# A change to a kernel

A Trainium2 kernel in raw Bass. Each change is traced through the code before it is run; then its result is given, and at the end why.

## The inputs

From the reference program:

~~~python
D_MODEL = 1024
BATCH = 1
SEQ = 512
DEPTH = 2
DEC_BATCH = 1
DEC_SEQ = 32
PAST_LEN = 512
CHUNK = 64
N_MIXERS = 2
N_GLA = (DEPTH + 1) // 2
N_DIFF = DEPTH // 2
GLA_HEADS = 4
GLA_DK = D_MODEL // 2 // GLA_HEADS
GLA_DV = D_MODEL // GLA_HEADS
GLA_RANK = 16
GLA_TAU = 16.0
GLA_IN = 2 * GLA_HEADS * GLA_DK + 2 * GLA_HEADS * GLA_DV + GLA_RANK
DIFF_HEADS = D_MODEL // 128
DIFF_HD = 64
DIFF_DV = 2 * DIFF_HD
DIFF_IN = DIFF_HEADS * (4 * DIFF_HD + DIFF_DV)
Q_BLOCK = 128
D_FF = 2816
CONV_W = 3
EPS = 1e-6
kernel_name = 'hybrid_gla_diffattn_convffn_stream_step'
~~~

The reference program's inputs, by name, type and shape:

~~~text
x_prompt: float32 [1, 512, 1024]
x_sample: float32 [1, 32, 1024]
state_gla: float32 [1, 1, 4, 128, 256]
cache_diff_k: float32 [1, 1, 512, 8, 2, 64]
cache_diff_v: float32 [1, 1, 512, 8, 128]
state_ffn_conv: float32 [2, 1, 2, 5632]
c_prompt: float32 [1, 1024]
c_sample: float32 [1, 1024]
norm_mix: float32 [2, 1024]
norm_ffn: float32 [2, 1024]
w_ada: float32 [2, 1024, 6144]
b_ada: float32 [2, 6144]
gla_w_in: float32 [1, 1024, 3088]
gla_w_alpha: float32 [1, 16, 512]
gla_b_alpha: float32 [1, 512]
gla_norm: float32 [1, 256]
gla_w_out: float32 [1, 1024, 1024]
diff_w_in: float32 [1, 1024, 3072]
diff_q_norm: float32 [1, 64]
diff_k_norm: float32 [1, 64]
diff_lambda: float32 [1, 4, 64]
diff_norm: float32 [1, 128]
diff_w_out: float32 [1, 1024, 1024]
ffn_w_in: float32 [2, 1024, 5632]
ffn_conv_w: float32 [2, 3, 5632]
ffn_conv_b: float32 [2, 5632]
ffn_w_out: float32 [2, 2816, 1024]
~~~

## The kernel

This version passes the check below. Parts that the changes do not touch are left out, as marked.

~~~python
import math
from contextlib import ExitStack
import concourse.bass as bass
from concourse import mybir
F32 = mybir.dt.float32
F32R = mybir.dt.float32r
BF16 = mybir.dt.bfloat16
U32 = mybir.dt.uint32
ALU = mybir.AluOpType
ACT = mybir.ActivationFunctionType
AX_X = mybir.AxisListType.X
P = 128
# ... lines 13 to 15 left out
BLOCK_COLS = 256
class Steps:
    def __init__(self, eng, sem):
        self.eng, self.sem, self.n, self.at = eng, sem, 0, 0
# ... lines 20 to 29 left out
def hybrid_stream_step(nc, A, O):
    D = A["x_prompt"].shape[2]
    TP, TS = A["x_prompt"].shape[1], A["x_sample"].shape[1]
    T = TP + TS
    KT = D // P
# ... lines 35 to 37 left out
    HALF = T // 2
    PB = TP - HALF
    GH, DK, DV = A["state_gla"].shape[2:]
    RANK = A["gla_w_alpha"].shape[1]
    NQ, NV = GH * DK, GH * DV
    DEPTH, _, FF2 = A["ffn_w_in"].shape
    FF = FF2 // 2
    FT = FF // P
    PAST = A["cache_diff_k"].shape[2]
    NPAST = PAST // P
    DH, _, HD = A["cache_diff_k"].shape[3:]
# ... lines 49 to 51 left out
    W = T + 2
    CH = [6, 6, 6, FT - 18]
    CMAX = max(CH)
    WB = KT * BLOCK_COLS
    ADA_TILES = 6 * KT
    assert T % 4 == 0 and DK == P and EV == P and sum(CH) == FT and all(c % 2 == 0 for c in CH)
    order = [("ada0", 8), ("qk", 4), ("v", 4), ("r", 4), ("gout", 4)]
    ffn_order = [("up", 0), ("up", 1), ("down", 0), ("up", 2), ("down", 1), ("up", 3), ("down", 2), ("down", 3)]
    nblk = lambda kind, c: CH[c] if kind == "up" else D // BLOCK_COLS
    order += [((0, k, c), nblk(k, c)) for k, c in ffn_order]
    order += [("dq", 4), ("dk", 4), ("dv", 4), ("dout", 4)]
    order += [((1, k, c), nblk(k, c)) for k, c in ffn_order]
    BASE, n = {}, 0
    for name, k in order:
        BASE[name] = n
        n += k
    NBLOCKS = n
    ride, n = {}, 0
    RIDES = ["qk", "v", "r", "gout", (0, "up", 0), (0, "up", 1), (0, "up", 3), "dq", "dk"]
    for name in RIDES:
        ride[name] = n
# ... lines 73 to 85 stand in the diff
        if name in READ_BY_ACT:
            a += k
        else:
            dd += k
        ff += max(1, k // 2)
    ROWS, n = {}, 0
    for name in ["v", "r", "dq", "dk", "dv"]:
# ... lines 93 to 96 left out
    with ctx:
        def sb(name, shape, dt=F32, c=ctx):
            return c.enter_context(nc.sbuf_tensor(name, shape, dt))
        def sem(name):
            return ctx.enter_context(nc.semaphore(name))
        ps = ctx.enter_context(nc.psum_tensor("ps", [P, 8, 512], F32))
        bank = lambda b: ps[:, b, :]
        xT = sb("xT", [P, KT, T])
        h_hi = sb("h_hi", [P, KT, T], F32R)
        h_lo = sb("h_lo", [P, KT, T], F32R)
# ... lines 107 to 113 left out
        ones = sb("ones", [P, P])
# ... lines 115 to 117 left out
        eps = sb("eps", [P, 1])
# ... lines 119 to 133 left out
        x_rows = sb("x_rows", [P, NR, D], c=pro)
# ... lines 135 to 137 left out
        sq = sb("sq", [P, 2, T], c=nrm)
        rstd = sb("rstd", [P, T], c=nrm)
        nrm.close()
        g = ExitStack()
        qk = sb("qk", [P, 2 * GH, T], c=g)
        v_r = sb("v_r", [P, NR, NV], c=g)
        r_r = sb("r_r", [P, NR, NV], c=g)
        alT = sb("alT", [RANK + 1, T], c=g)
# ... lines 146 to 162 left out
        act_hi = sb("act_hi", [P, 2, CMAX, W], F32R, c=f)
        act_lo = sb("act_lo", [P, 2, CMAX, W], F32R, c=f)
        up = sb("up", [P, 2, W + 2], c=f)
        cv1 = sb("cv1", [P, 2, W], c=f)
        cv = sb("cv", [P, 2, 2, W], c=f)
        f.close()
        d = ExitStack()
        q_r = sb("q_r", [P, NR, D], c=d)
        k_r = sb("k_r", [P, NR, D], c=d)
        vd_r = sb("vd_r", [P, NR, D], c=d)
# ... lines 173 to 179 left out
        qT = sb("qT", [P, T], c=d)
        kT = sb("kT", [P, T], c=d)
# ... lines 182 to 195 left out
        y_rows = sb("y_rows", [P, 2, D], c=e)
# ... lines 197 to 204 left out
        w_used = sem("w_used")
# ... lines 206 to 211 left out
        tile_done = sem("tile_done")
        tile_read_a = sem("tile_read_a")
        tile_read_d = sem("tile_read_d")
# ... lines 215 to 218 left out
        turned = sem("turned")
        turned_out = sem("turned_out")
        c_hi_ok = sem("c_hi_ok")
        c_st_ok = sem("c_st_ok")
# ... lines 223 to 228 stand in the diff
        h_ok = sem("h_ok")
        mod_ok = sem("mod_ok")
        up_ok = sem("up_ok")
        conv_ok = sem("conv_ok")
# ... lines 233 to 251 left out
        dif_w = A["diff_w_in"][0].rearrange("(k p) e -> p k e", p=P)
# ... lines 253 to 255 left out
        blk = lambda t, s, kt=KT: t[:, s, 0:kt * BLOCK_COLS].rearrange("p (k c) -> p k c", k=kt)
        ablk = lambda t: t[:, :].rearrange("p (k c) -> p k c", k=KT // 2)
        slot = lambda t, h, n=HALF, m=P: ps[0:m, 2 * (t % 2) + h, 0:n]
        def shared_ride(name, l=None):
            r = ride.get(name)
            if r is None:
# ... lines 262 to 265 left out
        def _(sp):
# ... lines 267 to 280 left out
            def load(n0, i, src, kt=KT):
                for j in range(2):
                    n = n0 + 2 * i + j
                    if not (isinstance(i, int) and n < 2):
                        sp.wait_ge(w_lo_ok, n - 1)
                    sp.dma_start(blk(w_raw, j, kt), src(i, j)).then_inc(w_in[j], 16)
            def phase(name, src, kt=KT, peel=False):
                pairs = dict(order)[name] // 2
                if peel:
                    load(BASE[name], 0, src, kt)
                with sp.Fori(1 if peel else 0, pairs) as i:
                    load(BASE[name], i, src, kt)
            col = lambda w, c0: (lambda i, j: w[:, :, bass.ds(c0 + (2 * i + j) * BLOCK_COLS, BLOCK_COLS)])
            phase("ada0", col(ada_w[0], 0), peel=True)
            phase("qk", col(gla_w, 0))
            sp.wait_ge(x_loaded, KT - 1)
# ... lines 297 to 300 left out
            phase("v", col(gla_w, 2 * NQ))
            phase("r", col(gla_w, 2 * NQ + NV))
            phase("gout", col(gla_o, 0))
            def ffn_loads(l):
                for kind, c in ffn_order:
                    c0 = sum(CH[:c])
                    if kind == "up":
                        phase((l, kind, c), lambda i, j, c0=c0: ffn_i[l][:, :, bass.ds(j * FF + (c0 + 2 * i) * P, BLOCK_COLS)])
# ... lines 309 to 321 stand in the diff
            sp.wait_ge(rows_free, ROWS["dv"] + 4 * NR + 2)
            ov = [O[6][0, 0].rearrange("t h e -> t (h e)"), O[7][0, 0].rearrange("t h e -> t (h e)")]
            sp.dma_start(ov[0].rearrange("(r p) e -> p r e", p=P), vd_r[:, 0:NPR, :]).then_inc(v_out, 16)
            sp.dma_start(ov[1], vd_r[0:TS, NPR, :]).then_inc(v_out, 16)
# ... lines 326 to 331 left out
            with sp.Fori(0, DH) as h:
# ... lines 333 to 339 left out
            load(BASE["dout"], 1, col(dif_o, 0))
# ... lines 341 to 352 left out
        def _(pool):
            pool.memset(ident[:, :], 0.0).then_inc(ident_zero, 1)
            pool.memset(ones[:, :], 1.0).then_inc(ident_zero, 1)
# ... lines 356 to 361 left out
            pool.memset(eps[:, :], EPS).then_inc(consts, 1)
# ... lines 363 to 371 left out
            def ada_loads(name):
                l, b0 = shared_ride(name)
                def pair(i):
                    for j in range(2):
                        for half in range(2):
                            a = 2 * (ride[name] + 2 * i + j) + half
                            if not (isinstance(i, int) and a < 1):
                                pool.wait_ge(a_lo_ok, a)
                            pool.dma_start(ablk(a_raw), ada_w[l][:, half * KT // 2:(half + 1) * KT // 2,
                                                                 bass.ds((b0 + 2 * i + j) * BLOCK_COLS, BLOCK_COLS)]).then_inc(a_in, 16)
                if ride[name] == 0:
                    pair(0)
                with pool.Fori(1 if ride[name] == 0 else 0, dict(order)[name] // 2) as i:
                    pair(i)
            for name in ("qk", "v", "r"):
# ... lines 387 to 399 left out
            with pool.Fori(0, DH) as h:
# ... lines 401 to 411 left out
        def _(pe):
# ... lines 413 to 419 left out
            h_parts = lambda t, k: [t[:, k, 0:HALF], t[:, k, HALF:T]]
            def rider(name, i, j, half):
                if name in ride:
                    a = ride[name] + 2 * i + j
                    pe.wait_ge(a_lo_ok, 2 * a + half + 1)
                    if half == 0:
                        pe.wait_ge(ada_free, a + 8)
                    out = ps[0:32, 7, 0:BLOCK_COLS]
                    for k in range(KT // 2):
                        c = c_st[:, half * KT // 2 + k, :]
                        pe.matmul(out, c, ablk(a_hi)[:, k, :], start=(half == 0 and k == 0), stop=False)
                        ins = pe.matmul(out, c, ablk(a_lo)[:, k, :], start=False, stop=(half == 1 and k == KT // 2 - 1))
                    ins.then_inc(ada_done, 1)
            def before(name):
                if READ_A[name] > 1:
# ... lines 435 to 460 stand in the diff
                            n = ROWS[name] + 2 * NR * i + NR * j + r
                            pe.wait_ge(rows_free, n + 1)
# ... lines 463 to 468 stand in the diff
                                pe.matmul(out, hh, wl, start=False, stop=False)
                                ins = pe.matmul(out, hl, wh, start=False, stop=(k == KT - 1))
# ... lines 471 to 484 stand in the diff
            for v, m in enumerate(sizes):
                ins = pe.transpose(ps[:, v // 4, (v % 4) * P:(v % 4) * P + m], vec_rows[0:m, v, :], ident[0:m, 0:m])
            ins.then_inc(turned, 1)
            pe.wait_ge(const_in, 32)
            for k in range(KT):
                if k >= 2:
                    pe.wait_ge(x_loaded, k - 1)
                for r in range(NPR):
# ... lines 493 to 498 stand in the diff
                for j in range(2):
                    n = 2 * i + j
                    pe.wait_ge(w_lo_ok, n + 1)
                    if not (isinstance(n, int) and n < 1):
# ... lines 503 to 505 left out
                        pe.matmul(out, c_st[:, k, :], blk(w_hi, j)[:, k, :], start=(k == 0), stop=False)
                        ins = pe.matmul(out, c_st[:, k, :], blk(w_lo, j)[:, k, :], start=False, stop=(k == KT - 1))
                    ins.then_inc(w_used, 1)
# ... lines 509 to 520 stand in the diff
            for k in range(KT):
                ins = products([slot(t, 0, m=RANK), slot(t, 1, m=RANK)], aw_hi[:, k, :], aw_lo[:, k, :],
                               h_parts(h_hi, k), h_parts(h_lo, k), k == 0, k == KT - 1)
            ins.then_inc(tile_done, 1)
            pe.wait_ge(x_loaded, KT - 1)
            rows("v")
            rows("r")
            before("gout")
            pe.wait_ge(rows_free, ROWS["dq"] + 2)
            for r, (c0, m) in enumerate(RT):
# ... lines 531 to 571 left out
                                        S[:, (s0 + c) % 3, h, :], start=False, stop=(c == nch - 1), skip_group_check=True)
                ins.then_inc(L["o_ok"], 1)
                pe.wait_ge(L["on_ok"], r + 1)
                for k in range(KT):
# ... lines 576 to 602 stand in the diff
            pe.sem_inc(L["a_turned"], 1)
            with pe.Fori(0, DH) as h:
                pe.wait_ge(L["qn_gained"], h + 1)
                pe.wait_ge(L["kc_in"], 16 * h + 16)
# ... lines 607 to 617 left out
                def scores(r):
# ... lines 619 to 624 left out
                    for c in range(2):
# ... lines 626 to 632 left out
                        else:
                            pe.matmul(ps[0:m, b + c, 0:PAST], q, kcT[s, :], start=True, stop=True)
                            ins = pe.matmul(ps[0:m, 3 - c, 0:TS], q, kT[s, TP:T], start=True, stop=True)
                    ins.then_inc(L["sc_ok"], 1)
                scores(0)
                for r, (c0, m) in enumerate(RT):
# ... lines 639 to 656 left out
                    for b in range(nb):
                        if r < NPR:
                            lhs, rhs = aT[:, b * m:(b + 1) * m], vd_r[:, b, bass.ds(h * EV, EV)]
                        elif b < NPAST:
# ... lines 661 to 665 left out
            for r, (c0, m) in enumerate(RT):
                pe.wait_ge(L["on3_ok"], r + 1)
                if r:
                    pe.wait_ge(L["on_lo"], NR + r)
                else:
                    pe.wait_ge(L["av_out"], NR * DH + 1)
                for k in range(KT):
# ... lines 673 to 679 stand in the diff
                if r >= 2:
                    pe.wait_ge(L["fin_out"], r - 1)
                for k in range(KT):
                    b = 2 * (r % 2) + k // 4
                    ins = pe.transpose(ps[0:m, b, (k % 4) * P:(k % 4 + 1) * P], xT[:, k, c0:c0 + m], ident[:, :])
                ins.then_inc(L["fin_turned"], 1)
        @block.scalar
        def _(act):
            step = Steps(act, act_step)
            A_ = act.activation
            def split(i, j, n0):
                if not (isinstance(i, int) and n0 + 2 * i + j < 2):
                    act.wait_ge(w_used, n0 + 2 * i + j - 1)
                act.wait_ge(w_in[j], 16 * i + 8 * n0 + 16)
                act.copy(w_hi[:, j, :], w_raw[:, j, :]).then_inc(w_hi_ok, 1)
            def next_split(name, i, j):
                split(i + 1 if j else i, 1 - j, BASE[name])
            def rider(name, i, j, half):
                if name in ride:
                    a = 2 * (ride[name] + 2 * i + j) + half
                    act.wait_ge(ada_done, a + 1)
                    act.wait_ge(a_in, 64 * i + 16 * (2 * (ride[name] + j) + half + 1))
                    act.copy(a_hi[:, :], a_raw[:, :]).then_inc(a_hi_ok, 1)
            def over(name, body, last=False):
                pairs = dict(order)[name] // 2
                with act.Fori(0, pairs - last) as i:
                    for j in range(2):
                        rider(name, i, j, 0)
                        next_split(name, i, j)
                        body(i, j, lambda: rider(name, i, j, 1))
                if last:
# ... lines 711 to 716 stand in the diff
                else:
                    act.wait_ge(tile_done, FIRST[name] + 2 * i + j + 1)
            def row_summed(name, i, j, r):
                if r == NR - 1:
                    act.wait_ge(w_used, BASE[name] + 2 * i + j + 1)
# ... lines 722 to 725 left out
            step.then(A_(cs[:, :], entry(0, 2 * KT), ACT.Silu))
            act.copy(norm_g[:, :, :], entry(1, 4 * KT).rearrange("p (l k) -> p l k", k=KT)).then_inc(tile_read_a, 1)
# ... lines 728 to 735 left out
            act.wait_ge(consts, 7)
            act.wait_ge(c_hi_ok, 1)
            act.copy(c_st[:, :, 0:2], cs[:, :].rearrange("p (g k) -> p k g", g=2)).then_inc(c_hi_ok, 1)
            for k in range(KT):
# ... lines 740 to 745 stand in the diff
            with act.Fori(1, 4) as i:
# ... lines 747 to 770 stand in the diff
                    A_(h_hi[:, k, TP:T], sq[:, k % 2, TP:T], ACT.Identity, bias=shift[:, k, 1:2]).then_inc(h_hi_ok, 1)
            norm(0)
            def qk_out(i, j, ride2):
                for t in range(2):
                    if t:
                        ride2()
                    summed("qk", i, j, t)
                    s = (TILE["qk"] + 2 * j + t) % 2
                    m = 4 * i + 2 * j + t
                    act.copy(qk[:, bass.ds(m, 1), 0:HALF], ps[:, 2 * s, None, 0:HALF])
                    act.copy(qk[:, bass.ds(m, 1), HALF:T], ps[:, 2 * s + 1, None, 0:HALF]).then_inc(tile_read_a, 1)
            over("qk", qk_out)
            act.wait_ge(phase_in, 64)
            act.copy(aw_hi[:, :, :], aw[:, :, :]).then_inc(L["aw_hi_ok"], 1)
            act.wait_ge(tile_done, FIRST["alow"] + 1)
            t = TILE["alow"]
            act.wait_ge(L["al_ok"], 1)
            act.copy(alT[0:RANK, 0:HALF], slot(t, 0, m=RANK))
            act.copy(alT[0:RANK, HALF:T], slot(t, 1, m=RANK)).then_inc(tile_read_a, 1)
            def rows_out(name, dst, func):
                def body(i, j, ride2):
                    for r, (c0, m) in enumerate(RT):
                        if r == 2:
                            ride2()
                        row_summed(name, i, j, r)
                        A_(dst[0:m, r, bass.ds((2 * i + j) * BLOCK_COLS, BLOCK_COLS)], ps[0:m, 4 + (NR * j + r) % 2, 0:BLOCK_COLS],
                           func).then_inc(rows_free, 1)
                over(name, body)
            rows_out("v", v_r, ACT.Copy)
            rows_out("r", r_r, ACT.Silu)
            for r, (c0, m) in enumerate(RT):
# ... lines 802 to 806 left out
                A_(tB[0:m, :], ps[0:m, 4, :], ACT.Abs).then_inc(L["logit_out"], 1)
                act.wait_ge(L["logit_out"], r + 1)
                step.then(A_(tB[0:m, :], tB[0:m, :], ACT.Exp, scale=-1.0))
                A_(tB[0:m, :], tB[0:m, :], ACT.Ln, bias=1.0).then_inc(L["lsp_ok"], 1)
# ... lines 811 to 814 left out
                A_(dec[:, :, 0:nch], last, ACT.Exp)
                A_(qe[:, 0:n], tA[:, 0:n], ACT.Exp)
                A_(tB[:, 0:n], tA[:, 0:n], ACT.Exp, scale=-1.0)
                A_(tC[:, 0:n], tC[:, 0:n], ACT.Exp, scale=-1.0).then_inc(L["exp_ok"], 1)
# ... lines 819 to 823 left out
                for h in range(GH):
                    ins = A_([tA, kd_r][h // 2][0:m, (h % 2) * DV:(h % 2 + 1) * DV], ps[0:m, [4, 6][h // 2], (h % 2) * DV:(h % 2 + 1) * DV], ACT.Square,
                             accum_out=stat[0:m, h:h + 1])
                step.then(ins)
                A_(stat[0:m, 4:4 + GH], stat[0:m, 0:GH], ACT.Sqrt, bias=eps[0:m, :], scale=1.0 / DV).then_inc(L["oss_ok"], 1)
                act.wait_ge(L["on_turned"], r + 1)
                if r == 0:
                    act.wait_ge(w_used, BASE["gout"])
# ... lines 832 to 838 stand in the diff
                    act.wait_ge(L["nc_turned"], l)
                else:
                    act.wait_ge(state_out, 32)
                done = {"up": 0}
# ... lines 843 to 848 stand in the diff
                    c0 = sum(CH[:c])
                    u0 = 2 * c0
                    if c >= 2:
                        act.wait_ge(w_used, BASE[(l, "down", c - 2)] + nblk("down", c - 2))
                    def body(i, j, ride2):
                        for t in range(2):
                            if t:
                                ride2()
# ... lines 857 to 859 left out
                            s = (TILE[name] + 2 * j + t) % 2
                            ft = j * FT + c0 + 2 * i + t
                            act.copy(up[:, t, 2:2 + HALF], ps[:, 2 * s, 0:HALF])
                            act.copy(up[:, t, 2 + HALF:2 + TP], ps[:, 2 * s + 1, 0:PB])
                            act.copy(up[:, t, TP + 4:T + 4], ps[:, 2 * s + 1, PB:HALF])
                            act.copy(up[:, t, TP + 2:TP + 4], conv_c[:, 6 * l + 4:6 * l + 6, bass.ds(ft, 1)].rearrange("p a b -> p (a b)"))
                            ends = ps[:, 2 * s + 1, PB - 2:PB - 2 + 2 * TS].rearrange("p (g t) -> p g t", g=2)[:, :, 0:2]
                            act.copy(new_conv[:, bass.ds(ft, 1), :].rearrange("p a (g t) -> p (a g) t", g=2), ends).then_inc(tile_read_a, 1)
                            act.wait_ge(tile_read_a, READ_A[name] + 4 * i + 2 * j + t + 1)
                            A_(cv1[:, t, :], up[:, t, 0:W], ACT.Identity, scale=conv_c[:, 6 * l, bass.ds(ft, 1)],
                               bias=conv_c[:, 6 * l + 3, bass.ds(ft, 1)]).then_inc(up_ok, 1)
                            if j:
                                pr_n = l * FT + c0 + 2 * i + t
                                act.wait_ge(conv_ok, l * (2 * FT + 2) + u + 3)
                                A_(cv[:, 1, t, :], cv[:, 1, t, :], ACT.Silu).then_inc(silu_ok, 1)
                                act.wait_ge(prod_ok, pr_n + 1)
                                act.copy(act_hi[:, c % 2, bass.ds(2 * i + t, 1), :], cv[:, 0, t, None, :]).then_inc(act_hi_ok, 1)
                    over(name, body)
            ffn(0)
            norm(2)
            def qkv_out(name, dst, which):
                def body(i, j, ride2):
                    for r, (c0, m) in enumerate(RT):
                        if r == 2:
                            ride2()
                        row_summed(name, i, j, r)
                        src = ps[0:m, 4 + (NR * j + r) % 2, 0:BLOCK_COLS]
                        if which < 2:
                            k = which * 4 * NR + 2 * NR * i + NR * j + r
                            act.wait_ge(L["ssq_used"], k + 1)
                            b = (NR * j + r) % 2
                            A_(ssq[0:m, b * BLOCK_COLS:(b + 1) * BLOCK_COLS], src, ACT.Square).then_inc(L["ssq_ok"], 1)
                        A_(dst[0:m, r, bass.ds((2 * i + j) * BLOCK_COLS, BLOCK_COLS)], src, ACT.Copy).then_inc(rows_free, 1)
                over(name, body)
            qkv_out("dq", q_r, 0)
            qkv_out("dk", k_r, 1)
            act.wait_ge(L["ssq_used"], 2 + 8 * NR)
            A_(rs[:, :, :, :], ss[:, :, :, :], ACT.Sqrt, bias=eps[:, :], scale=1.0 / HD).then_inc(L["rs_ok"], 1)
            qkv_out("dv", vd_r, 2)
            act.wait_ge(L["lam_ok"], 1)
            A_(stat[:, 34:36], stat[:, 32:34], ACT.Exp).then_inc(L["lam_ok"], 1)
            act.sem_inc(L["av_out"], 1)
            with act.Fori(0, DH) as h:
# ... lines 903 to 905 left out
                def exps(r):
# ... lines 907 to 910 left out
                    elif r >= 2:
# ... lines 912 to 914 left out
                    for c in range(2):
                        b = 4 + 2 * (r % 2) + c
                        nk = (r + 1) * P if r < NPR else PAST
                        ins = A_(pr[0:m, r % 2, c, 0:nk], ps[0:m, b, 0:nk], ACT.Exp, scale=SCALE, bias=stat[0:m, s0 + c:s0 + c + 1],
                                 accum_out=stat[0:m, s0 + 2 + c:s0 + 3 + c])
                        if r == NPR:
                            ins = A_(pr[0:m, r % 2, c, PAST:PAST + TS], ps[0:m, 3 - c, 0:TS], ACT.Exp, scale=SCALE,
                                     bias=stat[0:m, s0 + c:s0 + c + 1], accum_out=stat[0:m, s0 + 4 + c:s0 + 5 + c])
                    ins.then_inc(L["p_ok"], 1)
                exps(0)
                for r, (c0, m) in enumerate(RT):
# ... lines 926 to 937 left out
                    A_(osq[0:m, :], ps[0:m, 1, 0:EV], ACT.Square, accum_out=oss[0:m, r, bass.ds(h, 1)]).then_inc(L["av_out"], 1)
                    act.wait_ge(L["av_out"], n + 2)
            A_(ors[:, :, :], oss[:, :, :], ACT.Sqrt, bias=eps[:, :], scale=1.0 / EV).then_inc(L["osq_ok"], 1)
            for r, (c0, m) in enumerate(RT):
                act.wait_ge(L["on_turned"], NR + r + 1)
# ... lines 943 to 949 stand in the diff
                if r >= 2:
                    act.wait_ge(L["fin_stored%d" % (r % 2)], 16 * (r // 2))
                for b in range(2):
                    ins = act.copy(y_rows[0:m, r % 2, b * 512:(b + 1) * 512], ps[0:m, 2 * (r % 2) + b, :])
                ins.then_inc(L["fin_out"], 1)
        @block.vector
        def _(dve):
# ... lines 957 to 962 left out
            def next_split(name, i, j):
                split(i + 1 if j else i, 1 - j, BASE[name])
# ... lines 965 to 972 left out
            def over(name, body, last=False, per=0):
                pairs = dict(order)[name] // 2
                riding = name in ride
                with dve.Fori(0, pairs - last) as i:
                    step.loop(i, per + 2 * riding)
                    for j in range(2):
                        def rider(half):
                            if riding:
                                dve.wait_ge(a_hi_ok, 2 * (ride[name] + 2 * i + j) + half + 1)
                                TT(a_lo[:, :], a_raw[:, :], f32(a_hi[:, :]), ALU.subtract).then_inc(a_lo_ok, 1)
                        rider(0)
                        next_split(name, i, j)
                        body(i, j, lambda: rider(1))
                        if riding:
                            a = ride[name] + 2 * i + j
                            l, b0 = shared_ride(name)
                            dve.wait_ge(ada_done, 2 * a + 3)
                            ada_out(l, b0 + 2 * i + j)
                            ada_sum(l, b0 + 2 * i + j, a + 9)
                step.end(pairs - last)
                if last:
                    next_split(name, pairs - 1, 0)
                    body(pairs - 1, 0, lambda: None)
                    body(pairs - 1, 1, lambda: None)
# ... lines 997 to 1000 left out
            def ada_main(i):
                for j in range(2):
                    next_split("ada0", i, j)
                    dve.wait_ge(w_used, 2 * i + j + 1)
# ... lines 1005 to 1010 stand in the diff
            step.at, step.n = before_loop + 6, 0
# ... lines 1012 to 1033 stand in the diff
                                  op0=ALU.add, op1=ALU.subtract)
                    ins.then_inc(h_ok, 1)
            def stream_out(name, junk):
                def body(i, j, ride2):
                    for t in range(2):
                        if t:
                            ride2()
                            dve.wait_ge(w_used, BASE[name] + 2 * i + j + 1)
                        else:
                            dve.wait_ge(tile_done, FIRST[name] + 2 * i + j + 1)
                        dve.wait_ge(tile_read_d, READ_D[name] + 4 * i + 2 * j + t)
                        s = (TILE[name] + 2 * j + t) % 2
                        m = 4 * i + 2 * j + t
                        for gq, c, b, c1 in ((0, slice(0, HALF), 0, 0), (0, slice(HALF, TP), 1, 0), (1, slice(TP, T), 1, PB + junk)):
                            x = xT[:, bass.ds(m, 1), c].rearrange("p a t -> p (a t)")
# ... lines 1049 to 1051 left out
                        ins.then_inc(tile_read_d, 1)
                return body
            norm(0)
            over("qk", lambda i, j, ride2: ride2())
# ... lines 1056 to 1058 left out
            over("v", lambda i, j, ride2: ride2())
            over("r", lambda i, j, ride2: ride2())
            dve.wait_ge(w_used, BASE["gout"])
            dve.memset(att[:, :], 0.0)
            dve.memset(S[:, 0, :, :], 0.0).then_inc(L["s_zero"], 1)
            for r, (c0, m) in enumerate(RT):
# ... lines 1065 to 1069 left out
                if r == 0:
                    dve.wait_ge(rows_free, ROWS["dq"] + 2)
# ... lines 1072 to 1082 left out
                q, k = qk[:, 0:GH, c0:c0 + m], qk[:, GH:2 * GH, c0:c0 + m]
# ... lines 1084 to 1111 left out
                step.then(dve.reciprocal(stat[0:m, 8:8 + GH], stat[0:m, 4:4 + GH]))
# ... lines 1113 to 1117 left out
                for b in range(2):
                    k4 = slice(4 * b, 4 * b + 4)
                    ins = TT(h_lo[:, k4, c0:c0 + m], ps[:, b, 0:4 * m].rearrange("p (k t) -> p k t", k=4), f32(h_hi[:, k4, c0:c0 + m]),
                             ALU.subtract)
                    if r >= NR - 2 and b == 0:
                        ins.then_inc(tile_read_d, 1)
                ins.then_inc(L["on_lo"], 1)
            add_bias(gate, 0, 2)
            over("gout", stream_out("gout", 0))
            def ffn(l):
                norm(2 * l + 1)
                add_bias(gate, l, 5)
                dve.wait_ge(w_used, BASE[(l, "up", 0)])
                if l == 0:
                    dve.wait_ge(state_out, 32)
                for t in range(2):
                    dve.memset(up[:, t, 0:2], 0.0).then_inc(conv_ok, 1)
                for kind, c in ffn_order:
                    name = (l, kind, c)
                    last = l == DEPTH - 1 and (kind, c) == ffn_order[-1]
                    if kind == "down":
                        over(name, stream_out(name, 2), last=last)
                        continue
                    c0 = sum(CH[:c])
                    def body(i, j, ride2):
                        for t in range(2):
                            if t:
                                ride2()
# ... lines 1146 to 1148 left out
                            step.then(STT(out=cv1[:, t, :], in0=up[:, t, 1:W + 1], scalar=w(1), in1=cv1[:, t, :], op0=ALU.mult, op1=ALU.add))
                            STT(out=cv[:, j, t, :], in0=up[:, t, 2:W + 2], scalar=w(2), in1=cv1[:, t, :], op0=ALU.mult,
                                op1=ALU.add).then_inc(conv_ok, 1)
                            if j:
# ... lines 1153 to 1157 left out
                                TT(act_lo[:, c % 2, m1, :], cv[:, 0, t, None, :], f32(act_hi[:, c % 2, m1, :]), ALU.subtract).then_inc(act_ok, 1)
                    over(name, body, per=4)
# ... lines 1160 to 1169 left out
            norm(2)
            def sums(name, which):
                def body(i, j, ride2):
                    for r, (c0, m) in enumerate(RT):
                        k = which * 4 * NR + 2 * NR * i + NR * j + r
                        b = (NR * j + r) % 2
                        if r == 2:
                            ride2()
                        dve.wait_ge(L["ssq_ok"], k + 1)
                        dve.tensor_reduce(ss[0:m, r, which, bass.ds(4 * (2 * i + j), 4)],
                                          ssq[0:m, b * BLOCK_COLS:(b + 1) * BLOCK_COLS].rearrange("p (g d) -> p g d", d=HD),
                                          AX_X, ALU.add).then_inc(L["ssq_used"], 1)
                over(name, body)
            sums("dq", 0)
            sums("dk", 1)
            dve.wait_ge(L["rs_ok"], 1)
            step.then(dve.reciprocal(ss[:, :, :, :], rs[:, :, :, :]))
            over("dv", lambda i, j, ride2: ride2())
# ... lines 1188 to 1195 left out
            with dve.Fori(0, DH) as h:
# ... lines 1197 to 1206 left out
                dve.tensor_copy(qT[:, TP:T], ps[:, 3, 0:TS])
                dve.tensor_copy(kT[:, TP:T], ps[:, 3, TS:2 * TS]).then_inc(L["heads_outD"], 1)
# ... lines 1209 to 1223 left out
                for r, (c0, m) in enumerate(RT):
# ... lines 1225 to 1233 left out
                    step.then(dve.reciprocal(den, den))
# ... lines 1235 to 1240 left out
            step.then(dve.reciprocal(oss[:, :, :], ors[:, :, :]))
# ... lines 1242 to 1245 left out
            for r, (c0, m) in enumerate(RT):
                dve.wait_ge(L["on_hi"], NR + r + 1)
                for b in range(2):
                    k4 = slice(4 * b, 4 * b + 4)
                    ins = TT(h_lo[:, k4, c0:c0 + m], ps[:, b, 0:4 * m].rearrange("p (k t) -> p k t", k=4), f32(h_hi[:, k4, c0:c0 + m]),
# ... lines 1251 to 1253 left out
            over("dout", stream_out("dout", 0))
# ... lines 1255 to 1259 left out
def kernel(**inputs):
# ... lines 1261 to 1265 left out
    for name in _INS:
        a = np.ascontiguousarray(inputs[name])
        arrays[f"in_{name}"] = a
        aps[name] = nc.dram_tensor(f"in_{name}", a.shape, mybir.dt.from_np(a.dtype), kind="ExternalInput").ap()
# ... lines 1270 to 1276 left out
    outs = [nc.dram_tensor(f"out_{i}", s, F32, kind="ExternalOutput").ap() for i, s in enumerate(shapes)]
# ... lines 1278 to 1280 left out
~~~

## The check

Each version is built for the chip and then run in the instruction-level simulator with its race detector on. The run must end, and the outputs must be finite and agree with the reference within bounds. A version can fail by a data race, a semaphore race, a deadlock, NaN or inf, wrong values, a read of memory that it has not written, or a refusal by the build. The simulator fills memory that was never written with NaN and refuses most reads of bytes that still belong to an earlier tile.

## Change 1, to the kernel above

~~~diff
--- before.py
+++ after.py
@@ -73,13 +73,15 @@
         n += dict(order)[name]
     assert n == 2 * ADA_TILES // 2 - 8
     TILE, n = {}, 0
-    tiles = [("norm0", 1), ("qk", 8), ("alow", 1), ("gout", 8), ("norm1", 1)]
+    tiles = [("qk", 8), ("alow", 1), ("gout", 8)]
     ffn_tiles = lambda l: [((l, k, c), 2 * nblk(k, c)) for k, c in ffn_order]
-    tiles += ffn_tiles(0) + [("norm2", 1), ("dout", 8), ("norm3", 1)] + ffn_tiles(1)
+    tiles += ffn_tiles(0) + [("dout", 8)] + ffn_tiles(1)
     for name, k in tiles:
         TILE[name] = n
         n += k
-    READ_BY_ACT = {n for n, _ in tiles if n in ("qk", "alow") or n[:4] == "norm" or "up" in n}
+    READ_BY_ACT = {n for n, _ in tiles if n in ("qk", "alow") or "up" in n}
+    BEFORE_NORM = {1: "gout", 2: (0, "down", len(CH) - 1), 3: "dout"}
+    AFTER_NORM = ["qk", (0, "up", 0), "dq", (1, "up", 0)]
     READ_A, READ_D, FIRST, a, dd, ff = {}, {}, {}, 1, 2, 0
     for name, k in tiles + [("end", 0)]:
         READ_A[name], READ_D[name], FIRST[name] = a, dd, ff
@@ -223,6 +225,8 @@
         x_loaded = sem("x_loaded")
         sq_ok = sem("sq_ok")
         sq_used = sem("sq_used")
+        sums_done = sem("sums_done")
+        root_ok = sem("root_ok")
         rms_used = sem("rms_used")
         xs_ok = sem("xs_ok")
         h_hi_ok = sem("h_hi_ok")
@@ -309,13 +313,13 @@
                     else:
                         phase((l, kind, c), col(ffn_o[l][:, c0:c0 + CH[c], :], 0), kt=CH[c])
             ffn_loads(0)
+            phase("dq", col(dif_w, 0))
             sp.wait_ge(w_used, BASE["dq"])
             bc = lambda ap: ap.partition_broadcast(P)
             sp.dma_start(q_gain[:, :], bc(A["diff_q_norm"][0])).then_inc(phase_in, 16)
             sp.dma_start(k_gain[:, :], bc(A["diff_k_norm"][0])).then_inc(phase_in, 16)
             sp.dma_start(d_gain[:, :], bc(A["diff_norm"][0])).then_inc(phase_in, 16)
             sp.dma_start(lam_in[:, :, :], bc(A["diff_lambda"][0])).then_inc(phase_in, 16)
-            phase("dq", col(dif_w, 0))
             phase("dk", col(dif_w, D))
             phase("dv", col(dif_w, 2 * D))
             load(BASE["dout"], 0, col(dif_o, 0))
@@ -435,26 +439,43 @@
                     pe.wait_ge(tile_read_a, READ_A[name])
                 if READ_D[name] > 2:
                     pe.wait_ge(tile_read_d, READ_D[name])
-            def columns(name, parts_hi, parts_lo, kt=KT, widths=(HALF, HALF)):
+            def columns(name, parts_hi, parts_lo, kt=KT, widths=(HALF, HALF), after=None, squares=None):
                 before(name)
-                with pe.Fori(0, dict(order)[name] // 2) as i:
+                def pair(i):
                     for j in range(2):
                         pe.wait_ge(w_lo_ok, BASE[name] + 2 * i + j + 1)
                         for t in range(2):
                             if name in READ_BY_ACT:
-                                pe.wait_ge(tile_read_a, READ_A[name] + 4 * i + 2 * j + t - 1)
+                                wait, n = tile_read_a, READ_A[name] + 4 * i + 2 * j + t - 1
                             else:
-                                pe.wait_ge(tile_read_d, READ_D[name] + 4 * i + 2 * j + t - 1)
+                                wait, n = tile_read_d, READ_D[name] + 4 * i + 2 * j + t - 1
+                            if not (isinstance(n, int) and n < 1):
+                                pe.wait_ge(wait, n)
                             s = (TILE[name] + 2 * j + t) % 2
                             out = [ps[:, 2 * s, 0:widths[0]], ps[:, 2 * s + 1, 0:widths[1]]]
                             for k in range(kt):
+                                if after is not None and isinstance(i, int) and j == t == 0:
+                                    pe.wait_ge(h_ok, after * KT + k + 1)
                                 c = slice(t * P, (t + 1) * P)
                                 ins = products(out, blk(w_hi, j, kt)[:, k, c], blk(w_lo, j, kt)[:, k, c],
                                                parts_hi(k), parts_lo(k), k == 0, k == kt - 1)
                             ins.then_inc(w_used if t else tile_done, 1)
                             rider(name, i, j, t)
-            def rows(name):
-                with pe.Fori(0, dict(order)[name] // 2) as i:
+                            if squares and 4 * i + 2 * j + t:
+                                sum_squares(squares, 4 * i + 2 * j + t - 1)
+                phase(name, pair, after is not None, squares)
+                if squares:
+                    sum_squares(squares, KT - 1)
+            def phase(name, pair, peel=False, unroll=False):
+                pairs = dict(order)[name] // 2
+                straight = pairs if unroll else int(peel)
+                for i in range(straight):
+                    pair(i)
+                if straight < pairs:
+                    with pe.Fori(straight, pairs) as i:
+                        pair(i)
+            def rows(name, after=None):
+                def pair(i):
                     for j in range(2):
                         pe.wait_ge(w_lo_ok, BASE[name] + 2 * i + j + 1)
                         for r, (c0, m) in enumerate(RT):
@@ -463,6 +484,8 @@
                             b = 4 + (NR * j + r) % 2
                             out = ps[0:m, b, 0:BLOCK_COLS]
                             for k in range(KT):
+                                if after is not None and isinstance(i, int) and j == r == 0:
+                                    pe.wait_ge(h_ok, after * KT + k + 1)
                                 hh, hl = h_hi[:, k, c0:c0 + m], h_lo[:, k, c0:c0 + m]
                                 wh, wl = blk(w_hi, j)[:, k, :], blk(w_lo, j)[:, k, :]
                                 pe.matmul(out, hh, wh, start=(k == 0), stop=False)
@@ -471,14 +494,12 @@
                             ins.then_inc(w_used if r == NR - 1 else rows_done, 1)
                             if r in (1, NR - 1):
                                 rider(name, i, j, int(r > 1))
-            def norm(which):
-                t = TILE["norm%d" % which]
-                before("norm%d" % which)
-                for k in range(KT):
-                    pe.wait_ge(sq_ok, which * KT + k + 1)
-                    pe.matmul(slot(t, 0), ones[:, :], sq[:, k % 2, 0:HALF], start=(k == 0), stop=(k == KT - 1))
-                    pe.matmul(slot(t, 1), ones[:, :], sq[:, k % 2, HALF:T], start=(k == 0), stop=(k == KT - 1)) \
-                      .then_inc(sq_used if k < KT - 1 else tile_done, 1)
+                phase(name, pair, after is not None)
+            def sum_squares(which, k):
+                pe.wait_ge(sq_ok, which * KT + k + 1)
+                pe.matmul(ps[:, 4, 0:HALF], ones[:, :], sq[:, k % 2, 0:HALF], start=(k == 0), stop=(k == KT - 1))
+                pe.matmul(ps[:, 5, 0:HALF], ones[:, :], sq[:, k % 2, HALF:T], start=(k == 0), stop=(k == KT - 1)) \
+                  .then_inc(sq_used if k < KT - 1 else sums_done, 1)
             pe.wait_ge(consts, 7)
             pe.wait_ge(vec_in, 16 * (5 + 3 * DEPTH))
             sizes = [2 * KT, 4 * KT, DEPTH * ADA_TILES] + [2 * FT] * (6 * DEPTH)
@@ -493,6 +514,8 @@
                     ins = pe.transpose(ps[:, 4 + k % 2, r * P:(r + 1) * P], x_rows[:, r, k * P:(k + 1) * P], ident[:, :])
                 ins = pe.transpose(ps[:, 6, k * TS:(k + 1) * TS], x_rows[0:TS, NPR, k * P:(k + 1) * P], ident[0:TS, 0:TS])
                 ins.then_inc(turned, 1)
+            for k in range(KT):
+                sum_squares(0, k)
             pe.sem_inc(ada_done, 1)
             pe.wait_ge(c_st_ok, 1)
             def ada_main(i):
@@ -509,12 +532,8 @@
             ada_main(0)
             with pe.Fori(1, 4) as i:
                 ada_main(i)
-            def h_wait(which):
-                pe.wait_ge(h_ok, (which + 1) * KT)
             pe.wait_ge(turned_out, 1)
-            norm(0)
-            h_wait(0)
-            columns("qk", lambda k: h_parts(h_hi, k), lambda k: h_parts(h_lo, k))
+            columns("qk", lambda k: h_parts(h_hi, k), lambda k: h_parts(h_lo, k), after=0)
             t = TILE["alow"]
             pe.wait_ge(L["aw_ok"], 1)
             before("alow")
@@ -576,27 +595,25 @@
                     ins = pe.transpose(ps[:, k // 4, (k % 4) * m:(k % 4 + 1) * m], r_r[0:m, r, k * P:(k + 1) * P], ident[0:m, 0:m])
                 ins.then_inc(L["on_turned"], 1)
             pe.wait_ge(L["on_lo"], NR)
-            columns("gout", lambda k: h_parts(h_hi, k), lambda k: h_parts(h_lo, k))
+            columns("gout", lambda k: h_parts(h_hi, k), lambda k: h_parts(h_lo, k), squares=1)
             def ffn(l):
-                norm(2 * l + 1)
-                h_wait(2 * l + 1)
                 for kind, c in ffn_order:
                     if kind == "up":
-                        columns((l, kind, c), lambda k: h_parts(h_hi, k), lambda k: h_parts(h_lo, k))
+                        columns((l, kind, c), lambda k: h_parts(h_hi, k), lambda k: h_parts(h_lo, k),
+                                after=None if c else 2 * l + 1)
                     else:
                         pe.wait_ge(act_ok, l * FT + sum(CH[:c + 1]))
                         cp = lambda t: (lambda k: [t[:, c % 2, k, 0:HALF], t[:, c % 2, k, HALF:W]])
-                        columns((l, kind, c), cp(act_hi), cp(act_lo), kt=CH[c], widths=(HALF, W - HALF))
+                        columns((l, kind, c), cp(act_hi), cp(act_lo), kt=CH[c], widths=(HALF, W - HALF),
+                                squares=2 if BEFORE_NORM[2] == (l, kind, c) else None)
                 if l:
                     pe.wait_ge(L["nc_out"], l)
                 for gs in range(4):
                     ins = pe.transpose(ps[0:2 * FT, 6, gs * P:(gs + 1) * P], new_conv[:, :, gs], ident[:, :])
                 ins.then_inc(L["nc_turned"], 1)
             ffn(0)
-            norm(2)
-            h_wait(2)
             for name in ("dq", "dk", "dv"):
-                rows(name)
+                rows(name, after=2 if name == "dq" else None)
             pe.wait_ge(rows_free, ROWS["dv"] + 4 * NR + 2)
             pe.sem_inc(L["heads_turned"], 1)
             pe.sem_inc(L["av_ok"], 1)
@@ -673,7 +690,7 @@
                     ins = pe.transpose(ps[:, k // 4, (k % 4) * m:(k % 4 + 1) * m], q_r[0:m, r, k * P:(k + 1) * P], ident[0:m, 0:m])
                 ins.then_inc(L["on_turned"], 1)
             pe.wait_ge(L["on_lo"], 2 * NR)
-            columns("dout", lambda k: h_parts(h_hi, k), lambda k: h_parts(h_lo, k))
+            columns("dout", lambda k: h_parts(h_hi, k), lambda k: h_parts(h_lo, k), squares=3)
             ffn(1)
             pe.wait_ge(tile_read_d, READ_D["end"])
             for r, (c0, m) in enumerate(RT):
@@ -711,6 +728,31 @@
                     next_split(name, pairs - 1, 0)
                     body(pairs - 1, 0, lambda: None)
                     body(pairs - 1, 1, lambda: None)
+            def over_squared(name, which):
+                for i in range(dict(order)[name] // 2):
+                    for j in range(2):
+                        rider(name, i, j, 0)
+                        next_split(name, i, j)
+                        for t in range(2):
+                            m = 4 * i + 2 * j + t
+                            if m:
+                                act.wait_ge(tile_read_d, READ_D[name] + m)
+                                square(which, m - 1)
+                            if t == 0:
+                                rider(name, i, j, 1)
+                act.wait_ge(tile_read_d, READ_D[name] + KT)
+                square(which, KT - 1)
+                root(which)
+            def square(which, k):
+                if k >= 2:
+                    act.wait_ge(sq_used, which * (KT - 1) + k - 1)
+                elif which:
+                    act.wait_ge(h_ok, which * KT)
+                A_(sq[:, k % 2, :], xT[:, k, :], ACT.Square).then_inc(sq_ok, 1)
+            def root(which):
+                act.wait_ge(sums_done, which + 1)
+                A_(rstd[:, 0:HALF], ps[:, 4, 0:HALF], ACT.Sqrt, bias=eps[:, :], scale=1.0 / D)
+                A_(rstd[:, HALF:T], ps[:, 5, 0:HALF], ACT.Sqrt, bias=eps[:, :], scale=1.0 / D).then_inc(root_ok, 1)
             def summed(name, i, j, t):
                 if t:
                     act.wait_ge(w_used, BASE[name] + 2 * i + j + 1)
@@ -740,6 +782,11 @@
                 act.wait_ge(turned, k + 2)
                 act.copy(xT[:, k, 0:TP], ps[:, 4 + k % 2, :]).then_inc(x_loaded if k < KT - 2 else rows_free, 1)
             act.copy(xT[:, :, TP:T], ps[:, 6, 0:KT * TS].rearrange("p (k t) -> p k t", t=TS)).then_inc(x_loaded, 1)
+            for k in range(KT):
+                if k < 2:
+                    act.wait_ge(x_loaded, KT - 1)
+                square(0, k)
+            root(0)
             split(0, 0, 0)
             next_split("ada0", 0, 0)
             next_split("ada0", 0, 1)
@@ -747,24 +794,7 @@
                 next_split("ada0", i, 0)
                 next_split("ada0", i, 1)
             def norm(which):
-                if which:
-                    act.wait_ge(tile_read_d, READ_D["norm%d" % which])
-                else:
-                    act.wait_ge(x_loaded, KT - 1)
-                for k in range(KT):
-                    if k >= 2:
-                        act.wait_ge(sq_used, which * (KT - 1) + k - 1)
-                    elif which:
-                        act.wait_ge(h_ok, which * KT)
-                    A_(sq[:, k % 2, :], xT[:, k, :], ACT.Square).then_inc(sq_ok, 1)
-                act.wait_ge(tile_done, FIRST["norm%d" % which] + 1)
-                t = TILE["norm%d" % which]
-                if which:
-                    act.wait_ge(rms_used, which)
-                A_(rstd[:, 0:HALF], slot(t, 0), ACT.Sqrt, bias=eps[:, :], scale=1.0 / D)
-                A_(rstd[:, HALF:T], slot(t, 1), ACT.Sqrt, bias=eps[:, :], scale=1.0 / D).then_inc(tile_read_a, 1)
-                user = ["qk", (0, "up", 0), "dq", (1, "up", 0)][which]
-                act.wait_ge(w_used, BASE[user])
+                act.wait_ge(w_used, BASE[AFTER_NORM[which]])
                 for k in range(KT):
                     act.wait_ge(xs_ok, which * KT + k + 1)
                     A_(h_hi[:, k, 0:TP], sq[:, k % 2, 0:TP], ACT.Identity, bias=shift[:, k, 0:1])
@@ -832,7 +862,7 @@
                 for b in range(2):
                     ins = act.copy(h_hi[:, 4 * b:4 * b + 4, c0:c0 + m], ps[:, b, 0:4 * m].rearrange("p (k t) -> p k t", k=4))
                 ins.then_inc(L["on_hi"], 1)
-            over("gout", lambda i, j, ride2: ride2())
+            over_squared("gout", 1)
             def ffn(l):
                 norm(2 * l + 1)
                 if l:
@@ -843,6 +873,9 @@
                 for kind, c in ffn_order:
                     name = (l, kind, c)
                     last = l == DEPTH - 1 and (kind, c) == ffn_order[-1]
+                    if name == BEFORE_NORM[2]:
+                        over_squared(name, 2)
+                        continue
                     if kind == "down":
                         over(name, lambda i, j, ride2: ride2(), last=last)
                         continue
@@ -943,7 +976,7 @@
                 for b in range(2):
                     ins = act.copy(h_hi[:, 4 * b:4 * b + 4, c0:c0 + m], ps[:, b, 0:4 * m].rearrange("p (k t) -> p k t", k=4))
                 ins.then_inc(L["on_hi"], 1)
-            over("dout", lambda i, j, ride2: ride2())
+            over_squared("dout", 3)
             ffn(1)
             for r, (c0, m) in enumerate(RT):
                 act.wait_ge(L["fin_turned"], r + 1)
@@ -1005,6 +1038,8 @@
                     ada_out(0, 2 * i + j)
                     ada_sum(0, 2 * i + j, 2 * i + j + 1)
             ada_main(0)
+            dve.wait_ge(root_ok, 1)
+            dve.reciprocal(rstd[:, :], rstd[:, :]).then_inc(rms_used, 1)
             with dve.Fori(1, 4) as i:
                 step.at, step.n, before_loop = (i - 1) * 2 + step.n, 0, step.n
                 ada_main(i)
@@ -1012,22 +1047,29 @@
             def add_bias(dst, l, first):
                 b = b_ada[:, l, first * KT:(first + 1) * KT, None].broadcast_to([P, KT, 2])
                 step.then(TT(dst[:, :, :], ada[:, l, first * KT:(first + 1) * KT, :], b, ALU.add))
+            def invert(which):
+                dve.wait_ge(root_ok, which + 1)
+                dve.reciprocal(rstd[:, :], rstd[:, :]).then_inc(rms_used, 1)
             def norm(which):
                 l, sub = which // 2, which % 2
                 add_bias(shift, l, 3 * sub)
                 add_bias(gain, l, 3 * sub + 1)
                 ng = norm_g[:, 2 * sub + l, :, None].broadcast_to([P, KT, 2])
                 step.then(STT(out=gain[:, :, :], in0=gain[:, :, :], scalar=1.0, in1=ng, op0=ALU.add, op1=ALU.mult))
-                dve.wait_ge(tile_read_a, READ_A["norm%d" % which] + 1)
-                dve.reciprocal(rstd[:, :], rstd[:, :]).then_inc(rms_used, 1)
+                if which:
+                    invert(which)
                 dve.wait_ge(rms_used, which + 1)
-                for k in range(KT):
-                    if k >= 2:
-                        dve.wait_ge(h_ok, which * KT + k - 1)
+                def scaled(k):
                     for gq, c in ((0, slice(0, TP)), (1, slice(TP, T))):
                         ins = STT(out=sq[:, k % 2, c], in0=xT[:, k, c], scalar=gain[:, k, gq:gq + 1], in1=rstd[:, c],
                                   op0=ALU.mult, op1=ALU.mult)
                     ins.then_inc(xs_ok, 1)
+                scaled(0)
+                for k in range(KT):
+                    if k + 1 < KT:
+                        if k:
+                            dve.wait_ge(h_ok, which * KT + k)
+                        scaled(k + 1)
                     dve.wait_ge(h_hi_ok, which * KT + k + 1)
                     for gq, c in ((0, slice(0, TP)), (1, slice(TP, T))):
                         ins = STT(out=h_lo[:, k, c], in0=sq[:, k % 2, c], scalar=shift[:, k, gq:gq + 1], in1=f32(h_hi[:, k, c]),
~~~

### Trace

1. Hunks in order.
   - `tiles` loses norm0 to norm3. This shifts TILE, READ_A and FIRST, and adds BEFORE_NORM and AFTER_NORM.
   - Semaphores `sums_done` and `root_ok` are added.
   - SP: `phase("dq")` moves ahead of `sp.wait_ge(w_used, BASE["dq"])`.
   - PE: `columns` and `rows` get peeled or unrolled pairs, with `h_ok` waited per k. `sum_squares` writes banks 4 and 5.
   - PE prologue: the norm-0 sums run before `ada_main`.
   - ACT: `over_squared`, `square` and `root` are added, and `norm` loses its squares and its `rms_used` wait.
   - DVE: an early reciprocal, `invert`, and a `scaled` pipeline one k ahead.

2. Tile counts. New values: qk TILE 0, READ_A 1, FIRST 0; alow TILE 8, READ_A 9, FIRST 4; gout TILE 9, READ_A 10, READ_D 2, FIRST 5; (0,"up",0) TILE 17, READ_A 10, READ_D 10. The norms no longer raise `tile_done` or `tile_read_a`, so FIRST agrees with the increments: qk gives 4, alow 1. The two early `tile_read_d` units come from `if r >= NR - 2 and b == 0`, before gout. For gout tile n the wait is 2+n-1: n=0 gives 1, n=1 gives 2, n=7 gives 8, which is tiles 0 to 5 read. That frees the slot of tile n-2.

3. Does qk tile 0, now in banks 0 and 1, overwrite vector transposes still being read? Its wait value is 1-1=0 and is skipped. Before the first matmul PE waits `h_ok` 1. That increment follows DVE's earlier PSUM reads and, through `h_hi_ok`, ACT's. Tile 1 in banks 2 and 3 comes later still. Ordered.

4. Prologue. `sum_squares(0, 0)` overwrites bank 4, which held x transposes. It waits `sq_ok` 1, raised after ACT waits `x_loaded` 7 (six copies plus the last one), so the copies of k=6 and k=7 are behind it; the Trainium skill's PSUM page calls the ScalarE queue strict FIFO. The buffer `sq` may share space with `x_rows`; `x_loaded` 7 also implies the last `turned`, hence finished transposes. Square k=2 waits `sq_used` 1; k=7 waits 6. PE makes seven such increments, then `sums_done`.

5. Can the prologue stick? ACT: squares, root, then `split(0,0,0)`. PE: sums, then ada. DVE: `ada_main(0)`, then `root_ok` 1. Every need points backward. `ada_main` on PE needs `w_lo_ok`, which follows ACT's split and so follows root(0). Whatever bank ada uses, root's read of banks 4 and 5 is already over. Rows "v" writes bank 4 after qk, which waited `h_ok` behind `root_ok`.

6. `over_squared("gout", 1)` against PE and DVE, at i=0, j=0: PE does tile 0 and rider half 0, no sum because m=0. ACT does rider 0, the split and rider 1, then waits READ_D+1 = 3 and squares k=0. DVE drains tile 0 before `ride2()`, so 3 arrives. PE tile 1, which gives `w_used`, rider half 1, then sum 0. Middle, m=4: ACT's rider half 0 needs the preceding half's `ada_done`, which PE raises before sum 2; the split needs the preceding `w_used`, also raised before sum 2. ACT then waits READ_D+4 and squares 3; PE's sum 3 comes after tile 4. Last: wait READ_D+8, square 7, PE sum 7, root. No cycle.

7. Does the last `next_split` block ACT before its squares? In (0,"down",3), at i=1, j=1, it wants dq block 0 in `w_in`. Square 5 and square 6 come after it, and PE's tile 7 comes after sum 5. If SP still held dq behind `w_used` BASE["dq"], that would be a circle; the moved `phase("dq")` removes it. SP's dq loads need at most `w_lo_ok` BASE+2, which needs no gain vectors. The gains then load after `w_used`, as their storage requires. For gout, `ffn_loads(0)` follows directly. For dout, the SP lines after `load(BASE["dout"], 1, ...)` are left out; no printed line shows a wait there.

8. Aliasing of `sq` and `rstd` (1088+544 = 1632 floats) when written early. During gout they can lie over `qk` at the base of scope g; the readers are DVE's instructions in the GLA loop, all before `tile_read_d` 3. During (0,"down",3) they can lie over `act_hi`. One slot is 6*546 = 3276 floats, so 1632 floats from the base stay in slot 0. Down 3 reads `c % 2` = 1. Slot 0 was last read by down 2, finished before tile 0 of down 3 was drained. During dout they can lie over `q_r`, already transposed before `on_lo` 2*NR. The early write meets no live bytes in the printed layout.

9. The dropped `act.wait_ge(rms_used, which)`: could root overwrite `rstd` while DVE reads it? `square(which, 0)` waits `h_ok` which*KT, raised after the previous norm's last `scaled(7)`. Closed. New RAW: root, `root_ok`, reciprocal in place, `rms_used`, then `scaled`, with a wait at each hop, as the VectorE page's warning on same-engine reads demands.

10. DVE pipeline. `scaled(1)` writes sq slot 1, last read by sum 7, which finished before `sums_done`. At k=1: wait `h_ok` base+1, so h_lo 0 is done; h_hi 0 was awaited earlier; `scaled(2)` may take slot 0. At k=6: wait base+6, write slot 1, whose k=5 readers are done. At k=7 nothing more is scaled. ACT needs `xs_ok` k+1, always issued ahead.

11. PE per-k waits. The first tile waits `h_ok` up to after*KT+8, so all later tiles are covered. ACT starts writing h_hi only at `w_used` BASE[AFTER_NORM], when all earlier readers have finished. The dq rows overwrite banks 4 and 5 after `h_ok` 17, behind root(2). ACT writes `q_r` over sq only after the first row tile is summed, behind `h_ok` 24.

12. PSUM groups. Sums accumulate in banks 4 and 5 while tiles use 0 to 3 and the rider uses 7; the conv transposes use bank 6 after the sums. A `start` elsewhere cannot clear their bits, since the PSUM page limits clearing to the written bank.

13. Weighing: the riskiest access is the early `sq`/`rstd` write during (0,"down",3), closed by `act.wait_ge(tile_read_d, READ_D[name] + m)` together with slot parity 1. The riskiest order is the dq split, closed by the moved SP phase. What remains uncertain is the left-out SP lines before layer 1. The forecast is a pass.

Verdict before the run: it passes the check (chance of passing: 83 in 100).

### Result

The version passed the check.

## Why change 1 passed

A near version deadlocked:

~~~text
DeadlockException: Deadlock detected!
simulate(): machine quiescent with 42 timeline(s) still parked — deadlock:
  core 0 I-11096: parked on SemWait { wait: SyncWait { sync_type: semaphore, id: 104, ant_name: Some("w_in0"), wait_mode: sem_ge_imm, wait_value: Some(512), wait_reg: None }, receive_overhead_ns: 8 }
  core 0 I-15570: parked on SemWait { wait: SyncWait { sync_type: semaphore, id: 106, ant_name: Some("w_hi_ok"), wait_mode: sem_ge_reg, wait_value: None, wait_reg: Some("DVE_tmp_15567") }, receive_overhead_ns: 7 }
[cut]
~~~

From that version to this one:

~~~diff
--- before.py
+++ after.py
@@ -314,4 +314,5 @@
                         phase((l, kind, c), col(ffn_o[l][:, c0:c0 + CH[c], :], 0), kt=CH[c])
             ffn_loads(0)
+            phase("dq", col(dif_w, 0))
             sp.wait_ge(w_used, BASE["dq"])
             bc = lambda ap: ap.partition_broadcast(P)
@@ -320,5 +321,4 @@
             sp.dma_start(d_gain[:, :], bc(A["diff_norm"][0])).then_inc(phase_in, 16)
             sp.dma_start(lam_in[:, :, :], bc(A["diff_lambda"][0])).then_inc(phase_in, 16)
-            phase("dq", col(dif_w, 0))
             phase("dk", col(dif_w, D))
             phase("dv", col(dif_w, 2 * D))
~~~

The riskiest place is the last pair of `(0, "down", 3)`. `BASE["dq"]` is 62 and that phase starts at block 58. At i=1, j=1, `over_squared` calls `next_split`, which waits for `w_in[0]` at 16·2 + 8·58 + 16 = 512, the arrival of dq block 0. Only afterwards does ACT issue square 5. On PE, `sum_squares(2, 5)` waits `sq_ok` 22 and stands before tile 7, whose `w_used` increment is the 62nd.

In the near version SP ran `sp.wait_ge(w_used, BASE["dq"])` before `phase("dq")`, so SP waited for PE, PE for ACT and ACT for SP. Its message shows the wait `w_in0` at 512. It does not name the engine; the value fits this ACT wait. The other parked wait, on `w_hi_ok` through a DVE register, is likely DVE's split of the same block.

Here `phase("dq", col(dif_w, 0))` comes first, so block 0 arrives without `w_used` 62. Before the change the same SP order was harmless: PE's norm matmuls came after the whole down phase, so `w_used` 62 needed no square. The rule is the code's own wait order, and the message confirms it.

On a chip. No chip run of this version is shown, and a pass in the simulator leaves that open.

The trace in hindsight. Step 7 decided it: it named the dq split wait, square 5, sum 5 and tile 7, which is the circle of the near version's message. Step 8 rests on left-out lines: the placement of scopes `nrm`, `g`, `f` and `d` is not printed, so "The early write meets no live bytes in the printed layout" is an assumption about bases; the simulated pass supports it for this build. Step 7's doubt about unseen SP lines after `load(BASE["dout"], 1, ...)` is settled by the simulated pass: nothing there stalled the run.

To carry over. When work that one engine feeds to another is moved inside a weight-streaming phase, check whether the next phase's prefetch wait now stands before it, and whether the loader holds that prefetch behind the completion of the current phase.
